# A change to a kernel

A Trainium2 kernel in Tile. Each change is traced through the code before it is run; then its result is given, and at the end why.

## The inputs

From the reference program:

~~~python
D_MODEL = 2048
BATCH = 1
SEQ = 1024
DEPTH = 1
N_GROUPS = 4
GROUP_W = D_MODEL // N_GROUPS
D_MIX = N_GROUPS * GROUP_W
N_IN_BLOCKS = 15
CONV_W = 3
HG_HEADS = 4
HG_DK = GROUP_W // HG_HEADS
HG_CHUNK = 64
F_FLOOR = 1e-30
DA_HEADS = 4
DA_DV = GROUP_W // DA_HEADS
DA_DQK = DA_DV // 2
Q_BLOCK = 128
MASK_VALUE = -1e30
SG_CHUNK = 128
SG_GROUPS = 4
SG_CH = GROUP_W // SG_GROUPS
PLE_DIM = 256
ALPHA = (2 * DEPTH) ** 0.25
BETA = (8 * DEPTH) ** -0.25
LN_EPS = 1e-5
RMS_EPS = 1e-6
kernel_name = "hybrid_parallel_groups_conv_hgrn2_diffattn_sgu"
_first_inputs = setup_inputs
_narrow_inputs = setup_inputs
~~~

The reference program's inputs, by name, type and shape:

~~~text
x: float32 [1, 1024, 2048]
p: float32 [1, 1, 1024, 256]
w_in: float32 [1, 2048, 7680]
conv_w: float32 [1, 3, 512]
hgrn_lb: float32 [1, 512]
hgrn_norm_g: float32 [1, 512]
diff_lambda: float32 [1, 4, 64]
diff_norm_g: float32 [1, 512]
sg_ln_g: float32 [1, 512]
sg_ln_b: float32 [1, 512]
sg_w: float32 [1, 4, 128, 128]
sg_b: float32 [1, 4, 128]
w_out: float32 [1, 2048, 2048]
ln_g: float32 [1, 2048]
ln_b: float32 [1, 2048]
w_pe: float32 [1, 256, 2048]
w_pg: float32 [1, 2048, 2048]
~~~

## The kernel

This version passes the check below. Parts that the changes do not touch are left out, as marked.

~~~python
import math
from contextlib import ExitStack
import concourse.bass as bass
import concourse.tile as tile
from concourse import mybir
from concourse._compat import with_exitstack
F32 = mybir.dt.float32
F32R = mybir.dt.float32r
U8 = mybir.dt.uint8
AF = mybir.ActivationFunctionType
ALU = mybir.AluOpType
AX = mybir.AxisListType
PSUM = bass.MemoryType.PSUM
P = 128
SEQ = 1024
D = 2048
H = 512
NK = D // P
# ... lines 19 to 23 left out
MASKED = -1e30
LN_EPS = 1e-5
RMS_EPS = 1e-6
QK_SCALE = 64 ** -0.5
LEVELS = (1, 2, 4, 8, 16, 32, 64)
MASKED_LEVELS = 5
A_B, A_C, A_X, B_Q, B_F, B_I, C_Q, C_K, C_V, D_U, D_V, G_A, G_B, G_C, G_D = range(15)
@with_exitstack
def trunk_kernel(
# ... lines 33 to 44 left out
    sg_wT: bass.AP,
    ln_rows: bass.AP,
    masks: bass.AP,
    tri: bass.AP,
    out: bass.AP,
):
    nc = tc.nc
    V, S, G, T = nc.vector, nc.scalar, nc.gpsimd, nc.tensor
    const = ctx.enter_context(tc.tile_pool(name="const", bufs=1))
# ... lines 54 to 60 stand in the diff
    y_dram = [tc.dram_tile([P, SEQ], F32, name=f"y_dram{k}") for k in range(NK)]
# ... lines 62 to 70 stand in the diff
    hg_g = lambda j: chan_sb[:, 16 + j : 17 + j]
    nhalf = const.tile([P, 8], F32, name="nhalf")
    V.memset(nhalf, -0.5)
    S.copy(nhalf[:, 0:1], nhalf[:, 1:2])
    idle = const.tile([P, P], mybir.dt.bfloat16, name="idle")
    V.memset(idle, 0.0)
    for r in range(46):
        ps_idle = mx.tile([P, P], F32, tag="mx", name="ps_idle")
        T.matmul(ps_idle, lhsT=idle, rhs=idle, start=True, stop=True)
    lbt = const.tile([P, 4, 4], F32, name="lbt")
    lb_max, lb_e, lb, one_lb = lbt[:, 0], lbt[:, 1], lbt[:, 2], lbt[:, 3]
    da_g = const.tile([P, 4], F32, name="da_g")
# ... lines 83 to 89 stand in the diff
        S.activation(lb_e, lb_e, AF.Exp)
        V.tensor_copy(one_lb, lb_e)
        V.reciprocal(one_lb, one_lb)
        V.tensor_tensor(lb_e, lb_e, one_lb, op=ALU.mult)
        V.tensor_copy(lb, lb_e)
# ... lines 95 to 103 stand in the diff
        V.tensor_tensor(lamp, lamw[:, 0::2, :], lamw[:, 1::2, :], op=ALU.mult)
        V.tensor_reduce(lamt[:, 0:2], lamp, axis=AX.X, op=ALU.add)
        S.activation(lamt[:, 2:4], lamt[:, 0:2], AF.Exp)
        V.tensor_tensor(lamt[:, 5:6], lamt[:, 3:4], lamt[:, 2:3], op=ALU.subtract)
        V.tensor_scalar_add(neg_lam, lamt[:, 5:6], -LAM_INIT)
    queue = []
    def step():
        while queue:
            if next(queue[0], queue) is not queue:
                return
            queue.pop(0)
    def drain():
        while queue:
            step()
    early = lambda: tc.high_priority(offset=4000)
    hs = lambda t, h: t[:, h * H : (h + 1) * H]
    ch = lambda t: t.rearrange("p (c t) -> p c t", t=P)
# ... lines 121 to 127 stand in the diff
    )
    sums_dram = {
# ... lines 130 to 144 stand in the diff
    t1_dram = [tc.dram_tile([P, SEQ], F32, name=f"t1_{g}") for g in range(NG)]
    nx_dram = {n: [tc.dram_tile([P, 2, H], F32, name=f"{n}_{q}") for q in range(4)] for n in ("N1", "N4")}
    def w_raw(g, r, c):
        t = rpool.tile([P, SEQ], F32, tag="raw", name=f"b{r}{c}_{g}")
        src = w_in[col(g, c), 2 * (r - 1) : 2 * r]
        nc.sync.dma_start(t.rearrange("p (q w) -> p q w", q=2), src.rearrange("q p w -> p q w"))
        return t
    def w_split(raw):
        hi = wpool.tile([P, SEQ], F32R, tag="wh", name="wh")
        lo = wpool.tile([P, SEQ], F32R, tag="wl", name="wl")
        split(raw, hi, lo)
        return hi, lo
    def products(ps, w, xc, start, stop, every=0):
        (wh, wl), (xh, xl) = w, xc
        for k in range(8):
            c = slice(k * P, (k + 1) * P)
            for i3, (w_, x_) in enumerate(((wh, xh), (wh, xl), (wl, xh))):
                T.matmul(
# ... lines 163 to 167 left out
                    skip_group_check=True,
# ... lines 169 to 175 left out
    with tc.tile_pool(name="first", bufs=1) as first:
        sm = lambda name: first.tile([P, 2, H], F32, tag="sm", bufs=4, name=name)
        def x_build(what):
            with early():
                hi, lo = ([act.tile([P, 4, H], F32R, tag="act", name=f"{what}{i}{g}") for g in range(2)] for i in "hl")
# ... lines 181 to 202 left out
        def w_sums(name, w_src, rows1, rows2, kk):
            src = lambda r, c: w_src[2 * c - 2 : 2 * c, (rows1, rows2)[r - 1][kk]].rearrange("n p w -> p n w")
            d = {t: sums_dram[name][t][kk] for t in ("t1", "t2", "t3", "t4")}
            b22, b12, b11 = (got(f"s{r}{c}", src(r, c)) for r, c in ((2, 2), (1, 2), (1, 1)))
            yield
            put(ALU.add, d["t3"], b22, b22, b12)
            put(ALU.add, d["t1"], b12, b12, b11)
            put(ALU.add, d["t2"], b11, b11, b22)
            b21 = got("s21", src(2, 1))
            yield
            put(ALU.add, d["t4"], b21, b21, b11)
        b, chain, evs = {}, {}, {}
        def first_w(what, g):
            with early():
                if what == "P1":
                    b[g] = {"11": w_raw(g, 1, 1)}
                    return w_split(b[g]["11"])
# ... lines 220 to 232 stand in the diff
                return w_split(b[g].pop("t3" if what == "P7" else "t4"))
        def first_product(what, g, w=None):
            w = w or first_w(what, g)
            if what == "P1":
                chain[g] = pp.tile([P, H], F32, tag="pp", name=f"a{g}")
            ps = chain[g]
            products(ps, w, xs[{"P1": "A11", "P6": "S2", "P7": "S3", "P4": "A22"}[what]], what == "P1", True)
            if what in ("P1", "P7"):
                evs[g] = epool.tile([P, 2, H], F32, tag="e", name=f"ev{g}")
            S.copy(evs[g][:, {"P1": 0, "P6": 1, "P7": 1, "P4": 0}[what], :], ps)
            if what in ("P6", "P4"):
                i = 0 if what == "P6" else 1
                nc.scalar.dma_start(stash[g][:, i : i + 3 : 2, :], evs[g])
        ax = lambda n, dt=F32R: first.tile([P, 4, H], dt, tag="ax", bufs=4, name=n)
# ... lines 247 to 295 left out
        queue.extend([x_sums(q) for q in range(4)] + [w_sums(*HALVES[0], kk) for kk in range(8)])
        for g in range(5, NG):
            first_product("P1", g)
            step()
            if g == NG - 1:
                x_build("N1")
            first_product("P7", g - 1)
            first_product("P6", g)
            if g == NG - 1:
                x_build("A12")
            first_product("P4", g - 1)
        first_product("P7", NG - 1)
# ... lines 308 to 319 stand in the diff
            return wt(("W", "x1")[turns[0] % 2])
        bank = lambda n: pp.tile([P, H], F32, tag="pp", name=n)
        def second_w(g, what):
            with early():
                if what == "t1":
                    t = rpool.tile([P, SEQ], F32, tag="raw", name=f"t1_{g}")
                    nc.sync.dma_start(t, t1_dram[g])
                else:
                    t = w_raw(g, 2, int(what))
                return w_split(t)
        es, pbs = {}, {}
        def second(g):
            if g < NG:
                with early():
                    es[g] = e = [epool.tile([P, SEQ], F32, tag="e", name=f"e{c}_{g}") for c in range(2)]
                    for c in (1, 0):
                        src = stash[g][:, 2 * c : 2 * c + 2, :]
# ... lines 337 to 340 left out
            if g > 0:
                pb, f = pbs.pop(g - 1), es.pop(g - 1)
                products(pb, second_w(g - 1, "2"), xs["N4"], False, True, 2)
                V.tensor_tensor(hs(f[1], 0), pb, hs(f[1], 0), op=ALU.subtract)
                done[g - 1](f)
            if g < NG:
                pc = bank(f"c{g}")
                products(pc, second_w(g, "1"), xs["A12"], True, True, 2)
                V.tensor_tensor(hs(e[0], 0), hs(e[0], 0), pc, op=ALU.add)
        h_dram = {(b, j): tc.dram_tile([P, SEQ], F32, name=f"h{b}_{j}") for b in (C_K, C_V, C_Q, B_F, B_I, B_Q, D_V, D_U) for j in range(4)}
        def keep(b, j, e):
            nc.sync.dma_start(h_dram[b, j], e)
        def back(b, j, t):
            nc.gpsimd.dma_start(t, h_dram[b, j])
            return t
        def transpose_to(dst, src):
            for b in range(2):
# ... lines 358 to 367 stand in the diff
            ss = small.tile([P, 8], F32, tag="ss", name="ss")
            V.tensor_reduce(ss, sq, axis=AX.X, op=ALU.add)
            V.tensor_scalar(ss, ss, 1.0 / P, RMS_EPS, op0=ALU.mult, op1=ALU.add)
            rstd = small.tile([P, 8], F32, tag="rstd", name="rstd")
            G.tensor_tensor(rstd, ss, nhalf, op=ALU.pow)
            V.tensor_tensor(o, o, rstd.unsqueeze(2).broadcast_to([P, 8, P]), op=ALU.mult)
        def finish(o, norm, gt, y, kb):
            gt, y = ch(gt), ch(y)
            for b in range(2):
                ps = mx.tile([P, 4, P], F32, tag="mx", name="yt")
                for c in range(4):
                    T.transpose(ps[:, c, :], o[:, 4 * b + c, :], ident)
                c4 = slice(4 * b, 4 * b + 4)
# ... lines 381 to 389 left out
        def chan_a(j, e):
            z, y = e
            V.tensor_tensor(z, z, y, op=ALU.mult)
            V.tensor_scalar_mul(y, z, conv_w(2, j))
            V.scalar_tensor_tensor(y[:, 1:], z[:, :-1], conv_w(1, j), y[:, 1:], op0=ALU.mult, op1=ALU.add)
            V.scalar_tensor_tensor(y[:, 2:], z[:, :-2], conv_w(0, j), y[:, 2:], op0=ALU.mult, op1=ALU.add)
            nc.sync.dma_start(ya_dram[j], y)
        def gate_a(j, e):
            y = epool.tile([P, SEQ], F32, tag="e", name=f"ya{j}")
            nc.sync.dma_start(y, ya_dram[j])
            V.tensor_tensor(y, y, e[0], op=ALU.mult)
            S.activation(e[1], e[1], AF.Silu)
            V.tensor_tensor(y, y, e[1], op=ALU.mult)
            nc.sync.dma_start(y_dram[j], y)
        def turned(t, e):
            transpose_to(ch(t), ch(e))
            return ch(t)
        def unit_b(j):
            k, f, qt, lw = wt("k1"), back(B_F, j, wt("l1")), back(B_Q, j, wt("q1")), wtE()
            iv = back(B_I, j, wtE())
            yield
# ... lines 411 to 417 stand in the diff
            S.activation(lw, lw, AF.Ln)
            S.activation(f, f, AF.Ln, scale=1.0 / SPLIT)
            V.tensor_tensor(f, f, lw, op=ALU.add)
            yield
            vtok = turned(wt("vt"), iv)
            yield
            yield from mix_b(j, k, f, qt, vtok)
        def mix_b(j, kt, lt, qt, vtok):
            at = ch(wt("a1"))
            G.memset(at, 0.0)
# ... lines 428 to 430 left out
                    psg = mx.tile([P, 8, m], F32, tag="mx", name="gram")
# ... lines 432 to 445 left out
                    psg = mx.tile([P, 4, P], F32, tag="mx", name="gram")
# ... lines 447 to 454 left out
            for li, m in enumerate(LEVELS):
# ... lines 456 to 459 left out
                if m == 1:
                    S.activation(sg(e)[:, :, 0, :], sg(lt)[:, :, 1, :], AF.Exp, scale=0.5)
                    S.activation(sg(e)[:, :, 1, :], sg(lt)[:, :, 1, :], AF.Exp, scale=-0.5)
                    rs, ls = wtV(), wtV()
                    V.tensor_tensor(sg(rs)[:, :, 0, :], sg(qt)[:, :, 0, :], sg(e)[:, :, 1, :], op=ALU.mult)
                    V.tensor_tensor(sg(rs)[:, :, 1, :], sg(qt)[:, :, 1, :], sg(e)[:, :, 0, :], op=ALU.mult)
                    V.tensor_tensor(ls, kt, e, op=ALU.mult)
                else:
                    V.tensor_tensor(sg(e)[:, :, 0, :], cl, sg(lt)[:, :, 0, :], op=ALU.subtract)
                    S.activation(sg(e)[:, :, 0, :], sg(e)[:, :, 0, :], AF.Exp)
                    S.activation(sg(e)[:, :, 1, :], sg(lt)[:, :, 1, :], AF.Exp)
                    ls = rs = wtV()
                    V.tensor_tensor(sg(ls)[:, :, 0, :], sg(kt)[:, :, 0, :], sg(e)[:, :, 0, :], op=ALU.mult)
                    V.tensor_tensor(sg(ls)[:, :, 1, :], sg(qt)[:, :, 1, :], sg(e)[:, :, 1, :], op=ALU.mult)
# ... lines 474 to 479 stand in the diff
            S.activation(e, e, AF.Exp)
            V.tensor_tensor(kt, kt, e, op=ALU.mult)
            S.activation(lt, lt, AF.Exp)
            V.tensor_tensor(qt, qt, lt, op=ALU.mult)
            yield
            yield
            ktok = ch(wtV())
            transpose_to(ktok, ch(kt))
            o = ch(wtE())
            yield
            state = None
            for b in range(2):
                psu = mx.tile([P, 4, P], F32, tag="mx", name="upd")
                for c in range(4 if b == 0 else 3):
                    T.matmul(psu[:, c, :], lhsT=ktok[:, 4 * b + c, :], rhs=vtok[:, 4 * b + c, :], start=True, stop=True)
                pso = mx.tile([P, 4, P], F32, tag="mx", name="hgo")
                for c in range(4):
                    cg = 4 * b + c
                    T.matmul(pso[:, c, :], lhsT=at[:, cg, :], rhs=vtok[:, cg, :], start=(c == 0), stop=False)
# ... lines 499 to 505 stand in the diff
                        V.scalar_tensor_tensor(
                            nxt, state, ch(lt)[:, cg, P - 1 : P], psu[:, c, :], op0=ALU.mult, op1=ALU.add
                        )
                    state = nxt
                    states.append(state)
                yield
                for c in range(4):
                    cg = 4 * b + c
                    if cg > 0:
                        T.matmul(pso[:, c, :], lhsT=ch(qt)[:, cg, :], rhs=states[c], start=False, stop=(c == 3))
                S.copy(o[:, 4 * b : 4 * b + 4, :], pso)
            gt = gate_back("v1", 4 + j)
            rms(o, wtV())
            for _ in range(8):
                yield
            finish(o, hg_g(j), gt, wt("o"), 4 + j)
        def unit_c(j):
            kraw, vraw, qraw = back(C_K, j, wt("o")), back(C_V, j, wtE()), back(C_Q, j, wtE())
            yield
            yield
            kh = [wt(t, dt=F32R) for t in ("l1", "q1")]
            kl = [wt(t, dt=F32R) for t in ("k1", "v1")]
            for mp in range(2):
                own = slice(64 * mp, 64 * mp + 64)
                oth = slice(64 - 64 * mp, 128 - 64 * mp)
                src, hi = kraw[own, :], kh[mp][own, :]
# ... lines 532 to 538 stand in the diff
            qs = [wt(t, dt=F32R) for t in ("a1", "x1")]
            for mp in range(2):
                own = slice(64 * mp, 64 * mp + 64)
                oth = slice(64 - 64 * mp, 128 - 64 * mp)
                src, hi = qraw[own, :], qs[mp][own, :]
                S.copy(hi, src)
                V.tensor_tensor(qs[mp][oth, :], src, hi.bitcast(F32), op=ALU.subtract)
            yield
            yield
            yield
            yield from mix_c(j, kh, kl, qs, vtok)
        def mix_c(j, kh, kl, qs, vtok):
            o = ch(wt("o"))
# ... lines 552 to 558 stand in the diff
                    for pi, (a, b) in enumerate(cuts):
                        psc = mx.tile([P, H], F32, tag="mx", name="sc")
                        tiles.append(psc)
                        lhs = qs[mp][:, i * P : (i + 1) * P]
                        T.matmul(psc[:, : b - a], lhsT=lhs, rhs=kh[mp][:, a:b], start=True, stop=False)
                        T.matmul(psc[:, : b - a], lhsT=lhs, rhs=kl[mp][:, a:b], start=False, stop=True)
                        if b == n:
                            dg = psc[:, b - a - P : b - a]
                            V.tensor_tensor(dg, dg, causal, op=ALU.add)
                        V.tensor_reduce(mxs[:, pi : pi + 1], psc[:, : b - a], axis=AX.X, op=ALU.max)
                    nm = small.tile([P, 1], F32, tag="nm", name="nm")
                    if len(cuts) == 1:
                        V.tensor_scalar_mul(nm, mxs[:, 0:1], -QK_SCALE)
# ... lines 572 to 590 stand in the diff
            def turn(i, a_t):
                at = ch(wtW())
                for b in range((i + 4) // 4):
                    kn = min(4, i + 1 - 4 * b)
# ... lines 595 to 604 stand in the diff
                for kb in range(i + 1):
                    T.matmul(pso, lhsT=at[:, kb, :], rhs=vtok[:, kb, :], start=(kb == 0), stop=(kb == i))
                S.activation(o[:, i, :], pso, AF.Copy, scale=rc[:, 0:1])
            last = None
            for i in range(NCH):
                a_t, rc = scores(i)
                yield
                if last is not None:
# ... lines 613 to 615 left out
                last = (i, turn(i, a_t), rc)
# ... lines 617 to 626 left out
        def values_d(j):
            if not vd:
                vd.extend(wt(t).rearrange("p (c w) -> p c w", c=2) for t in ("v1", "x1", "l1", "k1"))
            e = back(D_V, j, wtE())
            for _ in range(4):
                yield
            for b in range(2):
                ps = mx.tile([P, 4, P], F32, tag="mx", name="tr")
                for c in range(4):
                    T.transpose(ps[:, c, :], ch(e)[:, 4 * b + c, :], ident)
                for i in range(2):
                    S.copy(vd[2 * b + i][:, :, j * P : (j + 1) * P], ps[:, 2 * i : 2 * i + 2, :])
                yield
        def norm_d(ws_bias):
            rows = wt("q1")
            nc.gpsimd.dma_start(rows, sg_rows[0:1, 0 : 2 * H].broadcast_to([P, 2 * H]))
            ln_g, ln_b = rows[:, 0:H], rows[:, H:]
            brow = wt("vt")
            nc.gpsimd.dma_start(brow[:, 0:H], sg_rows[0:1, 2 * H :].broadcast_to([P, H]))
            nc.gpsimd.dma_start(brow[:, H:], sg_wT)
            bias = brow[:, 0:H].rearrange("p (g t) -> p g t", t=P)
            ws = brow[:, H:].rearrange("p (g t) -> p g t", t=P)
            V.tensor_tensor(ws, ws, tril_t.unsqueeze(1).broadcast_to([P, 4, P]), op=ALU.mult)
            ws_bias.extend((ws, bias))
            mv = small.tile([P, 8, 2], F32, tag="mv", name="mv", bufs=1)
            for c in range(8):
                st = small.tile([P, 6], F32, tag="st", name="st")
                V.bn_stats(st, vd[c // 2][:, c % 2, :])
                V.bn_aggr(mv[:, c, :], st)
            rstd = small.tile([P, 8], F32, tag="rstd", name="rstd")
            ve = small.tile([P, 8], F32, tag="ss", name="ve")
            V.tensor_scalar_add(ve, mv[:, :, 1], LN_EPS)
            G.tensor_tensor(rstd, ve, nhalf, op=ALU.pow)
            for c in range(8):
                t = vd[c // 2][:, c % 2, :]
                V.scalar_tensor_tensor(t, t, mv[:, c, 0:1], ln_g, op0=ALU.subtract, op1=ALU.mult)
                V.scalar_tensor_tensor(t, t, rstd[:, c : c + 1], ln_b, op0=ALU.mult, op1=ALU.add)
                yield
        def unit_d(j, ws_bias):
            ws, bias = ws_bias
# ... lines 667 to 671 left out
                ps = mx.tile([P, 4, P], F32, tag="mx", name="sv")
# ... lines 673 to 686 left out
        done, ws_bias = {}, []
        def kept(g, more=()):
            def end(e):
                for (b, j), t in zip(PAIRS[g], e):
                    if b in (G_B, G_C):
                        gate_out(j + 4 * (b == G_B), t)
                    else:
                        if b == D_V:
                            S.activation(t, t, AF.Gelu_apprx_tanh)
                        keep(b, j, t)
                queue.extend(more)
            return end
        def kept_d(j):
            def end(e):
                S.activation(e[0], e[0], AF.Gelu_apprx_tanh)
                S.activation(e[1], e[1], AF.Silu)
                V.tensor_tensor(e[0], e[0], e[1], op=ALU.mult)
# ... lines 704 to 823 stand in the diff
        def onto_z(m, n, ps):
            V.tensor_tensor(z[m][:, n, :], z[m][:, n, :], ps, op=ALU.add)
        def stats_of(ms, ns):
            for m in ms:
                for n in ns:
                    V.bn_stats(stats[m][:, n, :], z[m][:, n, :])
        def evict(ps, put):
            with first_of_all():
                for n, m in pairs:
                    if ps[n] is not None:
                        put(n, m, ps[n][m])
        def pg_sums():
            name, w_src, rows1, rows2 = HALVES[1]
            for kk in range(8):
                ta, tb = (tail.tile([P, 2, 2, H], F32, tag=t, name=f"{t}{kk}") for t in ("lg", "lb"))
                b = {"22": ta[:, 0], "12": ta[:, 1], "11": tb[:, 0], "21": tb[:, 1]}
                for rc, t in b.items():
                    r, c = int(rc[0]), int(rc[1])
                    src = w_src[2 * c - 2 : 2 * c, (rows1, rows2)[r - 1][kk]]
                    nc.gpsimd.dma_start(t, src.rearrange("n p w -> p n w"))
                yield
                yield
                yield
                for t, o, i in (("t3", "22", "12"), ("t1", "12", "11"), ("t2", "11", "22"), ("t4", "21", "11")):
# ... lines 848 to 855 stand in the diff
        evict(psa, lambda n, m, ps: into_z(m, n + 2, ps, ALU.subtract))
        product(ops2, "S3", "t3", psa, cont=True)
        evict(psa, lambda n, m, ps: into_z(4 + m, n + 2, ps, ALU.subtract))
        product(ops2, "A22", "t4", psa, cont=True)
# ... lines 860 to 872 stand in the diff
                mv = tail.tile([P, 2], F32, tag="lnmv", name="lnmv", bufs=8)
                V.bn_aggr(mv, stats[m])
                rstd = tail.tile([P, 2], F32, tag="lnr", name="lnr", bufs=8)
                V.tensor_scalar_add(rstd[:, 0:1], mv[:, 1:2], LN_EPS)
                G.tensor_tensor(rstd[:, 1:2], rstd[:, 0:1], nhalf[:, 0:1], op=ALU.pow)
                mvs.append((mv, rstd))
            for n in range(4):
                for m in range(4):
                    mv, rstd = mvs[m]
                    t = z[4 * h + m][:, n, :]
                    V.scalar_tensor_tensor(t, t, mv[:, 0:1], lg[:, n, :], op0=ALU.subtract, op1=ALU.mult)
                    V.scalar_tensor_tensor(t, t, rstd[:, 1:2], lbias[:, n, :], op0=ALU.mult, op1=ALU.add)
# ... lines 885 to 888 left out
        def turn(h, lag):
            for _ in range(lag):
                yield
            for n in range(4):
                xt[n, h] = act.tile([P, 4, H], F32, tag="act", name=f"xt{n}{h}")
                for m in range(4):
                    ps = mx.tile([P, 4, P], F32, tag="mx", name="xt")
# ... lines 896 to 903 left out
        drain()
# ... lines 905 to 911 left out
        drain()
        held = lambda name: [act.tile([P, 4, H], F32, tag="act", name=f"{name}{n}") for n in range(2)]
# ... lines 914 to 916 left out
        for n in range(2):
# ... lines 918 to 921 left out
            if n == 0:
                drain()
# ... lines 924 to 930 left out
        drain()
        psa = [banks(0), banks(1)]
# ... lines 933 to 950 left out
        def ends(n, sg, half):
            wr, wh, wl = raw_tile("pe"), raw_tile("peh", F32R), raw_tile("pel", F32R)
# ... lines 953 to 960 left out
                ps = mx.tile([P, H], F32, tag="mx", name="pse")
# ... lines 962 to 983 left out
        def n4_build(kk):
            if kk % 4 == 0:
                n4.append([act.tile([P, 4, H], F32R, tag="act", name=f"n4{len(n4)}{i}") for i in range(2)])
            split(ops3.a_comb("N4", kk), *(t[:, kk % 4 : kk % 4 + 2, :] for t in n4[-1]))
        n4_of = lambda kk: [t[:, kk % 4 : kk % 4 + 2, :] for t in n4[kk // 4]]
        for n in range(2):
            psc = [None, None]
            psc[n] = banks(0)
            more = lambda kk: n4_build(kk) if n == 1 and kk % 2 == 0 else step()
# ... lines 993 to 1001 left out
        drain()
def _layout(inputs):
# ... lines 1004 to 1007 left out
    tiles = lambda w: w.reshape(w.shape[0] // P, P, 4, H).transpose(2, 0, 1, 3)
    cols = lambda v: v.reshape(-1, 4, P).transpose(2, 0, 1).reshape(P, -1)
    i, t = np.arange(P)[:, None], np.arange(P)[None, :]
    masks = [((i // (2 * m) == t // (2 * m)) & (i % (2 * m) < m) & (t % (2 * m) >= m)) for m in LEVELS[:MASKED_LEVELS]]
    masks[0] = masks[0] | (i == t)
    tri = [i == t, np.where(t <= i, 0.0, MASKED), i <= t]
# ... lines 1014 to 1031 left out
def kernel(**inputs):
# ... lines 1033 to 1037 left out
    for name, a in _layout(inputs).items():
        a = _np.ascontiguousarray(a)
        arrays[f"in_{name}_dram"] = a
        args.append(
            nc.dram_tensor(f"in_{name}_dram", a.shape, mybir.dt.from_np(a.dtype), kind="ExternalInput").ap()
        )
    args.append(nc.dram_tensor("out_0_dram", (SEQ, D), F32, kind="ExternalOutput").ap())
# ... lines 1045 to 1048 left out
~~~

## The check

Each version is built for the chip and then run in the instruction-level simulator with its race detector on. The run must end, and the outputs must be finite and agree with the reference within bounds. A version can fail by a data race, a semaphore race, a deadlock, NaN or inf, wrong values, a read of memory that it has not written, or a refusal by the build. The simulator fills memory that was never written with NaN and refuses most reads of bytes that still belong to an earlier tile. Tile gives a tile its slot at its first write; tiles of one tag take their slots in the order in which the code first writes them, while other ready work may be reordered; a deadlock over slots is found when the kernel is built.

## Change 1, to the kernel above

~~~diff
--- before.py
+++ after.py
@@ -54,7 +54,7 @@
     small = ctx.enter_context(tc.tile_pool(name="small", bufs=4))
     act = ctx.enter_context(tc.tile_pool(name="act", bufs=12))
     wpool = ctx.enter_context(tc.tile_pool(name="wpool", bufs=2))
-    rpool = ctx.enter_context(tc.tile_pool(name="rpool", bufs=5))
+    rpool = ctx.enter_context(tc.tile_pool(name="rpool", bufs=6))
     epool = ctx.enter_context(tc.tile_pool(name="epool", bufs=5))
     pp = ctx.enter_context(tc.tile_pool(name="pp", bufs=4, space=PSUM))
     mx = ctx.enter_context(tc.tile_pool(name="mx", bufs=4, space=PSUM))
@@ -62,9 +62,7 @@
     ya_dram = [tc.dram_tile([P, SEQ], F32, name=f"ya_dram{k}") for k in range(4)]
     g_dram = [tc.dram_tile([P, SEQ], F32, name=f"g_dram{k}") for k in range(8)]
     xln_dram = [tc.dram_tile([P, D], F32, name=f"xln_dram{m}") for m in range(NCH)]
-    tri_sb = const.tile([P, 3, P], F32, name="tri_sb")
-    ident, causal, tril_t = tri_sb[:, 0, :], tri_sb[:, 1, :], tri_sb[:, 2, :]
-    masks_sb = const.tile([P, MASKED_LEVELS, P], U8, name="masks_sb")
+    ident = const.tile([P, P], F32, name="ident")
     chan_sb = const.tile([P, 24], F32, name="chan_sb")
     conv_w = lambda tap, j: chan_sb[:, 4 * tap + j : 4 * tap + j + 1]
     lb_raw = chan_sb[:, 12:16]
@@ -83,7 +81,7 @@
     lamt = const.tile([P, 8], F32, name="lamt")
     neg_lam = lamt[:, 4:5]
     def small_setup(pool):
-        nc.gpsimd.dma_start(tri_sb, tri)
+        nc.gpsimd.dma_start(ident, tri[:, 0, :])
         nc.gpsimd.dma_start(chan_sb, chan)
         V.tensor_copy(lb_max, lb_raw)
         V.tensor_tensor(lb_e, lb_raw, lb_max, op=ALU.subtract)
@@ -95,9 +93,6 @@
         V.tensor_tensor(lb, lb, lb_e, op=ALU.subtract)
         V.tensor_scalar(one_lb, lb, -1.0, 1.0, op0=ALU.mult, op1=ALU.add)
         V.tensor_scalar_mul(da_g, chan_sb[:, 20:24], 1.0 - LAM_INIT)
-        mask_in = pool.tile([P, MASKED_LEVELS, P], mybir.dt.int32, tag="sm", bufs=4, name="mask_in")
-        nc.gpsimd.dma_start(mask_in, masks)
-        V.tensor_copy(masks_sb, mask_in)
         lamw = pool.tile([P, 4, 64], F32, tag="sm", bufs=4, name="lamw")
         nc.gpsimd.dma_start(lamw, lam_in.broadcast_to([P, 4, 64]))
         lamp = pool.tile([P, 2, 64], F32, tag="sm", bufs=4, name="lamp")
@@ -121,7 +116,7 @@
     def split(raw, hi, lo):
         S.copy(hi, raw)
         V.tensor_tensor(lo, raw, hi.bitcast(F32), op=ALU.subtract)
-    YORD = (2, 1, 3, 0)
+    YORD = (2, 3, 0, 1)
     HALVES = (
         ("o", w_out, [4 * g + k for g in YORD[:2] for k in range(4)], [4 * g + k for g in YORD[2:] for k in range(4)]),
         ("g", w_pg, list(range(8)), list(range(8, 16))),
@@ -130,15 +125,12 @@
         name: {t: [tc.dram_tile([P, 2, H], F32, name=f"{name}{t}_{kk}") for kk in range(8)] for t in ("t1", "t2", "t3", "t4")}
         for name, *_ in HALVES
     }
-    PAIRS = []
-    for j in range(4):
-        PAIRS += [((C_K, j), (C_V, j)), ((C_Q, j), (G_C, j))]
-    for j in range(4):
-        PAIRS += [((B_F, j), (B_I, j)), ((B_Q, j), (G_B, j))]
-    PAIRS += [((D_V, 0), (D_V, 1)), ((D_V, 2), (D_V, 3))]
-    PAIRS += [((D_U, j), (G_D, j)) for j in range(4)]
-    for j in range(4):
-        PAIRS += [((A_C, j), (A_X, j)), ((A_B, j), (G_A, j))]
+    u_c = [[((C_K, j), (C_V, j)), ((C_Q, j), (G_C, j))] for j in range(4)]
+    u_b = [[((B_F, j), (B_I, j)), ((B_Q, j), (G_B, j))] for j in range(4)]
+    u_a = [[((A_C, j), (A_X, j)), ((A_B, j), (G_A, j))] for j in range(4)]
+    u_d = [((D_U, j), (G_D, j)) for j in range(4)]
+    PAIRS = u_c[0] + u_c[1] + [((D_V, 0), (D_V, 1)), ((D_V, 2), (D_V, 3))] + u_d + u_c[2] + u_c[3]
+    PAIRS += u_b[0] + u_a[0] + u_b[1] + u_a[1] + u_b[2] + u_a[2] + u_b[3] + u_a[3]
     NG = len(PAIRS)
     col = lambda g, c: 4 * PAIRS[g][c - 1][0] + PAIRS[g][c - 1][1]
     stash = [tc.dram_tile([P, 4, H], F32, name=f"stash{g}") for g in range(NG)]
@@ -220,13 +212,12 @@
                 if what == "P6":
                     if "11" not in b[g]:
                         b[g]["11"] = w_raw(g, 1, 1)
-                    b11, b12, b22 = b[g]["11"], w_raw(g, 1, 2), w_raw(g, 2, 2)
+                    b11, b12, b22, b21 = b[g]["11"], w_raw(g, 1, 2), w_raw(g, 2, 2), w_raw(g, 2, 1)
                     V.tensor_tensor(b22, b22, b12, op=ALU.add)
                     V.tensor_tensor(b12, b12, b11, op=ALU.add)
                     nc.scalar.dma_start(t1_dram[g], b12)
                     V.tensor_tensor(b11, b11, b22, op=ALU.add)
                     w = w_split(b11)
-                    b21 = w_raw(g, 2, 1)
                     V.tensor_tensor(b21, b21, b11, op=ALU.add)
                     b[g] = {"t3": b22, "t4": b21}
                     return w
@@ -308,12 +299,109 @@
         x_build("N4")
         first_product("P4", NG - 1)
         drain()
+    ys = {}
+    first_of_all = lambda: tc.high_priority(offset=8000)
+    raw_tile = lambda name, dt=F32: rpool.tile([P, 2, H], dt, tag="raw", name=name)
+    etile = lambda name, dt=F32: epool.tile([P, 2, H], dt, tag="e", name=name)
+    USES = {
+        "S2": ("11", "21", "22"), "S3": ("11", "21"), "N1": ("21", "22"), "N4": ("11", "12", "21", "22"),
+        **{f"A{rc}": (rc,) for rc in ("11", "12", "21", "22")},
+    }
+    class Operands:
+        def __init__(self, name, w_src, rows1, rows2, a):
+            self.name, self.w, self.rows, self.a = name, w_src, (rows1, rows2), a
+            self.dram = sums_dram[name]
+        def b(self, what, kk, n=None):
+            s = raw_tile(what)
+            if what[0] == "b":
+                r, c = int(what[1]), int(what[2])
+                k = self.rows[r - 1][kk]
+                if n is None:
+                    nc.sync.dma_start(s, self.w[2 * c - 2 : 2 * c, k].rearrange("n p w -> p n w"))
+                else:
+                    nc.sync.dma_start(s, self.w[2 * c - 2 + n, k : k + 2].rearrange("k p w -> p k w"))
+            else:
+                src = self.dram[what]
+                if n is None:
+                    nc.sync.dma_start(s, src[kk])
+                else:
+                    for i in range(2):
+                        nc.sync.dma_start(s[:, i, :], src[kk + i][:, n, :])
+            return s
+        def a_comb(self, what, kk):
+            a = {rc: self.a(int(rc[0]), int(rc[1]), kk) for rc in USES[what]}
+            if what[0] == "A":
+                src = a[what[1:]]
+            else:
+                src = etile("at")
+                if what == "S3":
+                    V.tensor_tensor(src, a["11"], a["21"], op=ALU.subtract)
+                else:
+                    V.tensor_tensor(src, a["21"], a["22"], op=ALU.subtract)
+                if what in ("S2", "N4"):
+                    V.tensor_tensor(src, src, a["11"], op=ALU.subtract)
+                if what == "N4":
+                    V.tensor_tensor(src, src, a["12"], op=ALU.add)
+            return src
+        def a_split(self, what, kk):
+            hi, lo = etile("ah", F32R), etile("al", F32R)
+            split(self.a_comb(what, kk), hi, lo)
+            return hi, lo
+        def b_split(self, raw):
+            hi = wpool.tile([P, 2, H], F32R, tag="wh", name="th")
+            lo = wpool.tile([P, 2, H], F32R, tag="wl", name="tl")
+            split(raw, hi, lo)
+            return hi, lo
+    def product(ops, a, b, ps, n=None, more=lambda kk: None, cont=False, a_kept=None):
+        for kk in range(8):
+            with early():
+                if n is None:
+                    wh, wl = ops.b_split(ops.b(b, kk))
+                elif kk % 2 == 0:
+                    wh, wl = ops.b_split(ops.b(b, kk, n))
+                if kk % 2 == 0:
+                    ah, al = ops.a_split(a, kk) if a_kept is None else a_kept(kk)
+            for nn in (0, 1) if n is None else (n,):
+                wi = nn if n is None else kk % 2
+                for m in range(4):
+                    t = slice(m * P, (m + 1) * P)
+                    for i3, (l, w) in enumerate(((ah, wh), (al, wh), (ah, wl))):
+                        T.matmul(
+                            ps[nn][m],
+                            lhsT=l[:, kk % 2, t],
+                            rhs=w[:, wi, :],
+                            start=(not cont and kk == 0 and i3 == 0),
+                            stop=(kk == 7 and i3 == 2),
+                            skip_group_check=True,
+                        )
+            more(kk)
+            step()
+    def banks(n):
+        pool, tag = ((pp, "pp"), (mx, "mx"))[n]
+        return [pool.tile([P, H], F32, tag=tag, name=f"tk{n}{m}") for m in range(4)]
+    pairs = [(n, m) for n in range(2) for m in range(4)]
+    ops2 = Operands(
+        *HALVES[0],
+        lambda r, c, kk: ys[YORD[2 * (c - 1) + kk // 4], r - 1][:, kk % 4 : kk % 4 + 2, :],
+    )
+    xt = {}
+    ops3 = Operands(
+        *HALVES[1],
+        lambda r, c, kk: xt[2 * (c - 1) + kk // 4, r - 1][:, kk % 4 : kk % 4 + 2, :],
+    )
     with tc.tile_pool(name="work", bufs=1) as work:
         wt = lambda tag, shape=(P, SEQ), dt=F32, bufs=None: work.tile(
             list(shape), dt, tag=tag, name=tag, **({} if bufs is None else {"bufs": bufs})
         )
         wtE = lambda dt=F32: wt("E", dt=dt, bufs=2)
         wtW = lambda dt=F32: wt("W", dt=dt)
+        tri_sb = wt("tri", (P, 2, P))
+        causal, tril_t = tri_sb[:, 0, :], tri_sb[:, 1, :]
+        masks_sb = wt("masks", (P, MASKED_LEVELS, P), U8)
+        nc.sync.dma_start(tri_sb, tri[:, 1:, :])
+        mask_in = wt("k1", (P, MASKED_LEVELS, P), mybir.dt.int32)
+        nc.sync.dma_start(mask_in, masks)
+        G.tensor_copy(masks_sb, mask_in)
         turns = [0]
         def wtV():
             turns[0] += 1
@@ -358,10 +446,7 @@
                 ps = mx.tile([P, 4, P], F32, tag="mx", name="tr")
                 for c in range(4):
                     T.transpose(ps[:, c, :], src[:, 4 * b + c, :], ident)
-                if b == 0:
-                    S.copy(dst[:, 4 * b : 4 * b + 4, :], ps)
-                else:
-                    V.tensor_copy(dst[:, 4 * b : 4 * b + 4, :], ps)
+                S.copy(dst[:, 4 * b : 4 * b + 4, :], ps)
         def rms(o, sq):
             sq = ch(sq)
             G.tensor_tensor(sq, o, o, op=ALU.mult)
@@ -411,7 +496,7 @@
             yield
             S.activation(k, f, AF.Sigmoid, scale=-1.0)
             S.activation(f, f, AF.Sigmoid)
-            V.tensor_scalar_mul(k, k, one_lb[:, j : j + 1])
+            S.activation(k, k, AF.Copy, scale=one_lb[:, j : j + 1])
             V.tensor_scalar(f, f, one_lb[:, j : j + 1], lb[:, j : j + 1], op0=ALU.mult, op1=ALU.add)
             V.tensor_scalar_max(lw, f, SPLIT)
             V.tensor_scalar(f, f, F_FLOOR, SPLIT, op0=ALU.max, op1=ALU.min)
@@ -474,6 +559,7 @@
                 V.tensor_tensor(sg(lt)[:, :, 1, :], sg(lt)[:, :, 1, :], cl, op=ALU.add)
                 yield
                 yield
+                yield
                 gram(li, m, ls, rs)
             e = wtE()
             V.tensor_tensor(ch(e), ch(lt)[:, :, P - 1 : P].broadcast_to([P, 8, P]), ch(lt), op=ALU.subtract)
@@ -499,7 +585,7 @@
                 states = [state]
                 for c in range(4 if b == 0 else 3):
                     cg = 4 * b + c
-                    nxt = small.tile([P, P], F32, tag="state", name="state", bufs=4)
+                    nxt = wt("state", (P, P), bufs=4)
                     if cg == 0:
                         V.tensor_copy(nxt, psu[:, c, :])
                     else:
@@ -532,7 +618,7 @@
                 S.copy(hi, src)
                 S.copy(kh[mp][oth, :], src)
                 V.tensor_tensor(kl[mp][own, :], src, hi.bitcast(F32), op=ALU.subtract)
-                V.tensor_tensor(kl[mp][oth, :], src, hi.bitcast(F32), op=ALU.subtract)
+                S.copy(kl[mp][oth, :], kl[mp][own, :].bitcast(F32))
             yield
             vtok = turned(wt("vt"), vraw)
             yield
@@ -552,7 +638,8 @@
             def scores(i):
                 n = (i + 1) * P
                 cuts = [(0, n)] if n <= H else [(0, n // 2), (n // 2, n)]
-                es, sums = [], []
+                es = []
+                sm = small.tile([P, 2, 2], F32, tag="sm", name="sm")
                 for mp in range(2):
                     tiles = []
                     mxs = small.tile([P, 2], F32, tag="mxs", name="mxs")
@@ -572,19 +659,16 @@
                     else:
                         V.tensor_scalar(nm, mxs[:, 0:1], mxs[:, 1:2], -QK_SCALE, op0=ALU.max, op1=ALU.mult)
                     e = wtE()
-                    sm = small.tile([P, 2], F32, tag="sm", name="sm")
                     for pi, (a, b) in enumerate(cuts):
                         S.activation(
-                            e[:, a:b], tiles[pi][:, : b - a], AF.Exp, bias=nm, scale=QK_SCALE, accum_out=sm[:, pi : pi + 1]
+                            e[:, a:b], tiles[pi][:, : b - a], AF.Exp, bias=nm, scale=QK_SCALE, accum_out=sm[:, mp, pi : pi + 1]
                         )
-                    if len(cuts) == 2:
-                        V.tensor_tensor(sm[:, 0:1], sm[:, 0:1], sm[:, 1:2], op=ALU.add)
                     es.append(e)
-                    sums.append(sm[:, 0:1])
+                if len(cuts) == 2:
+                    V.tensor_tensor(sm[:, :, 0], sm[:, :, 0], sm[:, :, 1], op=ALU.add)
                 rc = small.tile([P, 4], F32, tag="rc", name="rc")
-                V.reciprocal(rc[:, 0:1], sums[0])
-                V.reciprocal(rc[:, 1:2], sums[1])
-                V.scalar_tensor_tensor(rc[:, 2:3], sums[0], neg_lam, rc[:, 1:2], op0=ALU.mult, op1=ALU.mult)
+                V.reciprocal(rc[:, 0:2], sm[:, :, 0])
+                V.scalar_tensor_tensor(rc[:, 2:3], sm[:, 0, 0:1], neg_lam, rc[:, 1:2], op0=ALU.mult, op1=ALU.mult)
                 a_t = es[0]
                 V.scalar_tensor_tensor(a_t[:, :n], es[1][:, :n], rc[:, 2:3], a_t[:, :n], op0=ALU.mult, op1=ALU.add)
                 return a_t, rc
@@ -595,10 +679,7 @@
                     pst = mx.tile([P, 4, P], F32, tag="mx", name="att")
                     for c in range(kn):
                         T.transpose(pst[:, c, :], ch(a_t)[:, 4 * b + c, :], ident)
-                    if b == 0:
-                        S.copy(at[:, 4 * b : 4 * b + kn, :], pst[:, :kn, :])
-                    else:
-                        V.tensor_copy(at[:, 4 * b : 4 * b + kn, :], pst[:, :kn, :])
+                    S.copy(at[:, 4 * b : 4 * b + kn, :], pst[:, :kn, :])
                 return at
             def values(i, at, rc):
                 pso = mx.tile([P, P], F32, tag="mx", name="pv")
@@ -704,120 +785,44 @@
                 keep(D_U, j, e[0])
                 queue.append(unit_d(j, ws_bias))
             return end
-        for j in range(8):
-            done[2 * j] = kept(2 * j)
-            done[2 * j + 1] = kept(2 * j + 1, [(unit_c, unit_b)[j // 4](j % 4)])
-        done[16] = kept(16, [values_d(0), values_d(1)])
-        done[17] = kept(17, [values_d(2), values_d(3), norm_d(ws_bias)])
-        for j in range(4):
-            done[18 + j] = kept_d(j)
-            done[22 + 2 * j] = lambda e, j=j: chan_a(j, e)
-            done[23 + 2 * j] = lambda e, j=j: gate_a(j, e)
+        for g, ((blk, j), _) in enumerate(PAIRS):
+            if blk in (C_K, B_F):
+                done[g] = kept(g)
+            elif blk in (C_Q, B_Q):
+                done[g] = kept(g, [(unit_c if blk == C_Q else unit_b)(j)])
+            elif blk == D_V:
+                done[g] = kept(g, [values_d(j), values_d(j + 1)] + ([norm_d(ws_bias)] if j == 2 else []))
+            elif blk == D_U:
+                done[g] = kept_d(j)
+            else:
+                done[g] = lambda e, f=chan_a if blk == A_C else gate_a, j=j: f(j, e)
         for g in range(NG + 1):
             second(g)
+        def y_in(g, h):
+            ys[g, h] = act.tile([P, 4, H], F32, tag="act", name=f"y{g}{h}")
+            for kk in range(4):
+                nc.sync.dma_start(ys[g, h][:, kk, :], y_dram[4 * g + kk][:, h * H : (h + 1) * H])
+        while len(queue) > 1:
+            step()
+        for h in range(2):
+            for g in YORD[:2]:
+                y_in(g, h)
+        psa = [banks(0), None]
+        product(ops2, "A11", "b11", psa, n=0)
         drain()
-        ys = {}
-        for g in YORD:
-            for h in range(2):
-                ys[g, h] = act.tile([P, 4, H], F32, tag="act", name=f"y{g}{h}")
-                for kk in range(4):
-                    nc.sync.dma_start(ys[g, h][:, kk, :], y_dram[4 * g + kk][:, h * H : (h + 1) * H])
+        for h in (1, 0):
+            for g in YORD[2:]:
+                y_in(g, h)
     with tc.tile_pool(name="tail", bufs=1, reuse_waits="tile") as tail:
-        first_of_all = lambda: tc.high_priority(offset=8000)
-        raw_tile = lambda name, dt=F32: rpool.tile([P, 2, H], dt, tag="raw", name=name)
         act2 = lambda name: tail.tile([P, 4, H], F32, tag="act2", bufs=4, name=name)
-        etile = lambda name, dt=F32: epool.tile([P, 2, H], dt, tag="e", name=name)
-        USES = {
-            "S2": ("11", "21", "22"), "S3": ("11", "21"), "N1": ("21", "22"), "N4": ("11", "12", "21", "22"),
-            **{f"A{rc}": (rc,) for rc in ("11", "12", "21", "22")},
-        }
-        class Operands:
-            def __init__(self, name, w_src, rows1, rows2, a):
-                self.name, self.w, self.rows, self.a = name, w_src, (rows1, rows2), a
-                self.dram = sums_dram[name]
-            def b(self, what, kk, n=None):
-                s = raw_tile(what)
-                if what[0] == "b":
-                    r, c = int(what[1]), int(what[2])
-                    k = self.rows[r - 1][kk]
-                    if n is None:
-                        nc.sync.dma_start(s, self.w[2 * c - 2 : 2 * c, k].rearrange("n p w -> p n w"))
-                    else:
-                        nc.sync.dma_start(s, self.w[2 * c - 2 + n, k : k + 2].rearrange("k p w -> p k w"))
-                else:
-                    src = self.dram[what]
-                    if n is None:
-                        nc.sync.dma_start(s, src[kk])
-                    else:
-                        for i in range(2):
-                            nc.sync.dma_start(s[:, i, :], src[kk + i][:, n, :])
-                return s
-            def a_comb(self, what, kk):
-                a = {rc: self.a(int(rc[0]), int(rc[1]), kk) for rc in USES[what]}
-                if what[0] == "A":
-                    src = a[what[1:]]
-                else:
-                    src = etile("at")
-                    if what == "S3":
-                        V.tensor_tensor(src, a["11"], a["21"], op=ALU.subtract)
-                    else:
-                        V.tensor_tensor(src, a["21"], a["22"], op=ALU.subtract)
-                    if what in ("S2", "N4"):
-                        V.tensor_tensor(src, src, a["11"], op=ALU.subtract)
-                    if what == "N4":
-                        V.tensor_tensor(src, src, a["12"], op=ALU.add)
-                return src
-            def a_split(self, what, kk):
-                hi, lo = etile("ah", F32R), etile("al", F32R)
-                split(self.a_comb(what, kk), hi, lo)
-                return hi, lo
-            def b_split(self, raw):
-                hi = wpool.tile([P, 2, H], F32R, tag="wh", name="th")
-                lo = wpool.tile([P, 2, H], F32R, tag="wl", name="tl")
-                split(raw, hi, lo)
-                return hi, lo
-        def product(ops, a, b, ps, n=None, more=lambda kk: None, cont=False, a_kept=None):
-            for kk in range(8):
-                with early():
-                    if n is None:
-                        wh, wl = ops.b_split(ops.b(b, kk))
-                    elif kk % 2 == 0:
-                        wh, wl = ops.b_split(ops.b(b, kk, n))
-                    if kk % 2 == 0:
-                        ah, al = ops.a_split(a, kk) if a_kept is None else a_kept(kk)
-                for nn in (0, 1) if n is None else (n,):
-                    wi = nn if n is None else kk % 2
-                    for m in range(4):
-                        t = slice(m * P, (m + 1) * P)
-                        for i3, (l, w) in enumerate(((ah, wh), (al, wh), (ah, wl))):
-                            T.matmul(
-                                ps[nn][m],
-                                lhsT=l[:, kk % 2, t],
-                                rhs=w[:, wi, :],
-                                start=(not cont and kk == 0 and i3 == 0),
-                                stop=(kk == 7 and i3 == 2),
-                                skip_group_check=True,
-                            )
-                more(kk)
-                step()
-        def banks(n):
-            pool, tag = ((pp, "pp"), (mx, "mx"))[n]
-            return [pool.tile([P, H], F32, tag=tag, name=f"tk{n}{m}") for m in range(4)]
-        pairs = [(n, m) for n in range(2) for m in range(4)]
-        ops2 = Operands(
-            *HALVES[0],
-            lambda r, c, kk: ys[YORD[2 * (c - 1) + kk // 4], r - 1][:, kk % 4 : kk % 4 + 2, :],
-        )
-        xt = {}
-        ops3 = Operands(
-            *HALVES[1],
-            lambda r, c, kk: xt[2 * (c - 1) + kk // 4, r - 1][:, kk % 4 : kk % 4 + 2, :],
-        )
         z = [None] * 8
         def z_in(i):
-            m = i // 2 + 4 * (i % 2)
-            z[m] = act2(f"z{m}") if m < 4 else act.tile([P, 4, H], F32, tag="act", name=f"z{m}")
-            nc.sync.dma_start(z[m].rearrange("p n w -> p (n w)"), x[m * P : (m + 1) * P, :])
+            for k in (2 * i, 2 * i + 1):
+                h, c, m = k // 8, k // 4 % 2, k // 8 * 4 + k % 4
+                if c == 0:
+                    z[m] = act2(f"z{m}") if m < 4 else act.tile([P, 4, H], F32, tag="act", name=f"z{m}")
+                src = x[m * P : (m + 1) * P, 2 * c * H : 2 * (c + 1) * H].rearrange("p (n w) -> p n w", w=H)
+                nc.sync.dma_start(z[m][:, 2 * c : 2 * c + 2, :], src)
         stats = [tail.tile([P, 4, 6], F32, tag=f"stats{m}", name="stats") for m in range(8)]
         def into_z(m, n, ps, op):
             V.scalar_tensor_tensor(z[m][:, n, :], z[m][:, n, :], ALPHA, ps, op0=ALU.mult, op1=op)
@@ -848,8 +853,8 @@
                     tc.keep_in_program_order(V.tensor_tensor(b[o], b[o], b[i], op=ALU.add))
                     nc.gpsimd.dma_start(sums_dram[name][t][kk], b[o])
                 yield
-        psa = [banks(0), banks(1)]
-        product(ops2, "A11", "b11", psa, more=z_in)
+        psa[1] = banks(1)
+        product(ops2, "A11", "b11", psa, n=1, more=z_in)
         queue.append(pg_sums())
         evict(psa, lambda n, m, ps: into_z(m, n, ps, ALU.add))
         product(ops2, "S2", "t2", psa, cont=True)
@@ -860,13 +865,14 @@
         evict(psa, lambda n, m, ps: into_z(4 + m, n, ps, ALU.add))
         stats_of(range(4, 8), (0, 1))
         psb = [banks(0), banks(1)]
+        product(ops2, "N1", "t1", psb)
+        evict(psb, lambda n, m, ps: onto_z(4 + m, n + 2, ps))
+        stats_of(range(4, 8), (2, 3))
+        drain()
         lg = tail.tile([P, 4, H], F32, tag="lg", name="lg")
         lbias = tail.tile([P, 4, H], F32, tag="lb", name="lbias")
         nc.sync.dma_start(lg.rearrange("p n w -> p (n w)"), ln_rows[0:1, :].broadcast_to([P, D]))
         nc.sync.dma_start(lbias.rearrange("p n w -> p (n w)"), ln_rows[1:2, :].broadcast_to([P, D]))
-        product(ops2, "N1", "t1", psb)
-        evict(psb, lambda n, m, ps: onto_z(4 + m, n + 2, ps))
-        stats_of(range(4, 8), (2, 3))
         def norm(h):
             mvs = []
             for m in range(4 * h, 4 * h + 4):
~~~

### Trace

**Step 1. The hunks, in order.**
- `rpool` goes from 5 to 6 buffers of tag `raw` (4096 bytes each).
- In `const`, `tri_sb` and `masks_sb` give way to `ident` [P, P]. `small_setup` loads `tri[:, 0, :]` and drops the mask load.
- `YORD` becomes (2, 3, 0, 1), and `PAIRS` is reordered.
- In P6, `b21` is loaded earlier.
- The Strassen helpers move above the `work` pool, and `causal`, `tril_t` and `masks_sb` move into it.
- `transpose_to`, `turn` and `unit_b` move some work to ScalarE. `mix_b` gains a `yield`. `state` moves from `small` to `work`.
- `kl[mp][oth]` becomes a copy, and `sm` becomes [P, 2, 2].
- `done` is built by block. Half of the A11 product runs inside `work`.
- `z_in` loads halves, `psa[1]` is taken later, and `lg`/`lbias` come after N1 and a drain.

**Step 2. Space.** Is there room for the sixth `raw` buffer? Per partition:
- `act` 12 × 8192 = 98304; `wpool` 4 × 4096 = 16384; `rpool` 24576; `epool` 20480. Sum 159744.
- The SBUF page of the Trainium skill gives about 208 KiB usable, so about 53,000 bytes remain.
- `first`: `sm` 16384 + `ax` 32768 = 49152.
- `work`: nine 4096-byte tags (o, v1, x1, l1, k1, q1, vt, a1, W) and two `E` make 45056. Adding `tri` 1024, `masks` 640 and `state` 2048 gives 48768.
- `tail`: `act2` 32768, `lg` and `lb` 16384, `stats` 768, `lnmv` and `lnr` about 512. Sum 50432.
- `const` (ident 512, idle 256, chan 96 and small ones) is about 1050. The printed `small` tags come to about 1000.

The largest total is about 159744 + 50432 + 2050 = 212226, under the limit by some 600 bytes. Against the old version the growth in `first` and `tail` is 4096 − 1024 − 640 − 2048 = 384 bytes. Tiles in left-out lines cannot be counted, so a small risk stays.

**Step 3. Constants.** Who writes `ident` before a transpose reads it? `nc.gpsimd.dma_start(ident, tri[:, 0, :])` does, and `_layout` puts `i == t` at index 0. `tri[:, 1:, :]` is [P, 2, P], holding the causal rows and then `i <= t`, so `tri_sb[:, 0, :]` is causal and `tri_sb[:, 1, :]` is the tril mask. `mask_in` is 5 × 128 × 4 = 2560 bytes in tag `k1`, which holds 4096. `G.tensor_copy(masks_sb, mask_in)` touches only SBUF, so the no-PSUM rule for GpSimd is kept, and values 0 and 1 survive the cast. The next `k1` tile is first written after it in code order and waits for the copy. The readers of `causal` and `tril_t` that are printed all stand inside `work`.

**Step 4. `raw` slots.** Can the earlier `b21` block? At `first_product("P6", g)`, `t3` of g−1 has already been consumed by P7. Live are `t4` of g−1, b11, b12, b22 and b21, five of six. If priority pulls the loads ahead of P7, `t3` makes six, and P7's split of `t3` needs none of the later tiles. The peak rose by one and so did the buffers. The first groups' order is left out.

**Step 5. Group order and queue.** The pairs number 4 + 2 + 4 + 4 + 16 = 30, as before. `col`, `stash` and `done` all index through `PAIRS`. Trips: g=0 (C_K,0) gives `kept`; g=1 (C_Q,0) queues `unit_c(0)`; g=4 (D_V,0) queues values 0 and 1; g=5 queues values 2 and 3 and `norm_d`; g=6 to 9 are `kept_d`; g=29 (A_B,3) is `gate_a`, with `f` and `j` bound as defaults. Does `vd`, held in v1, x1, l1 and k1 across units, now collide with `unit_c(2)`? The queue runs only `queue[0]` and pops it at its end, and `unit_d(3)` is queued before `unit_c(2)`, so `vd` has its last reader by then.

**Step 6. Mixing units.** In `scores`, with one cut only `sm[:, mp, 0]` is written and only `sm[:, :, 0]` is read. With two cuts all four columns are written before the add. `rc[:, 0:2]` gets both reciprocals, and `rc[:, 2:3]` is the same product as before, so no unwritten column is read.

`S.copy(kl[mp][oth, :], kl[mp][own, :].bitcast(F32))` copies the residual written on the line above; the residual is already rounded, so the values match. It moves between 64-partition halves as the neighbouring `S.copy(kh[mp][oth, :], src)` does.

`AF.Copy` with a [P, 1] scale multiplies per partition. ScalarE may read PSUM, so the copies out of `ps` and `pst` are legal. `state` needs four slots: in b=1 the carried state and three new ones, exactly `bufs=4`.

**Step 7. The early half product.** Are `y_dram[8..15]` written when `y_in` runs? `while len(queue) > 1: step()` leaves at most the last queued unit. The last append is at (B_Q,3), so that unit is `unit_b(3)`, which writes index 7. Groups C (8–11) and D (12–15) are complete in code, and Tile tracks the DRAM tiles.

`a("11")` reads `ys[YORD[kk // 4], 0]`, that is groups 2 and 3, both loaded. With n=0, kk=0 loads `w[0, 8:10]`, kk=2 `w[0, 10:12]`, kk=6 `w[0, 14:16]`; odd kk reuse that pair through `wi = 1`. `HALVES` uses the same `YORD`, so weight rows and operands agree, `w_sums` included.

**Step 8. Slots and banks there.** `psa[0]` takes the four `pp` banks, which only `second` used earlier, while `unit_b(3)` steps inside `product` on `mx`. Do those two block each other? They share neither PSUM tag nor `work` tile; `ah` and `al` come from `epool`. `banks(1)` is taken after `drain()`. `act`: A12 and N4 hold eight, four `ys` fill twelve; the other `ys` follow when second's operands are released, then four `z`. Eight plus four is twelve.

The n=1 pass starts only its own banks with `start=True`. S2 then continues all eight with `cont=True`; on the PSUM page's account a start clears only its own bank, so `psa[0]` keeps its sum.

**Step 9. `z_in` and the normalisation rows.** i=0 gives k=0,1: m=0,1, columns 0–1023. i=2 gives k=4,5: m=0,1, columns 1024–2047. i=4 gives m=4,5 new. i=7 gives k=14,15: m=6,7, second half. All 16 halves are loaded, and each tile is created at c=0.

`pg_sums` uses tags `lg` and `lb`. It yields 4 × 8 = 32 times; S2, S3, A22 and N1 give 32 steps, and `drain()` finishes it before `lg` is made. The order over those single slots is therefore plain, and `lg` precedes `norm`.

**Step 10. Forecast.** No fault was followed to a failure. The riskiest new access is the A11 read of `ys` before the queue is empty; `while len(queue) > 1` with `unit_b(3)` last closes it. What remains is the narrow space total in `tail` and slot behaviour in left-out lines. The version is expected to pass.

Verdict before the run: it passes the check (chance of passing: 85 in 100).

### Result

The version passed the check. It also gave the right result on a Trainium2 chip.

## Why change 1 passed

A near version deadlocked:

~~~text
DeadlockException: Deadlock detected!
Tile l1_5355 (needed by I-5359, InstTensorCopy from kernel.py::618) is waiting for a slot of tag 'l1' (without tag= or offset=, a tile's tag is its name) of pool 'work' (bufs=1); all of that tag's slots are held by l1_4914.
Tile x1_5405 (needed by I-5408, InstTensorCopy from kernel.py::630) is waiting for a slot of tag 'x1' (without tag= or offset=, a tile's tag is its name) of pool 'work' (bufs=1); all of that tag's slots are held by x1_4913.
[cut]
~~~

From that version to this one:

~~~diff
--- before.py
+++ after.py
@@ -130,6 +130,6 @@
     u_a = [[((A_C, j), (A_X, j)), ((A_B, j), (G_A, j))] for j in range(4)]
     u_d = [((D_U, j), (G_D, j)) for j in range(4)]
-    PAIRS = [((D_V, 0), (D_V, 1)), ((D_V, 2), (D_V, 3))] + u_c[0] + u_d[:2] + u_c[1] + u_d[2:] + u_c[2]
-    PAIRS += u_a[0] + u_c[3] + u_a[1] + u_b[0] + u_b[1] + u_a[2] + u_b[2] + u_b[3] + u_a[3]
+    PAIRS = u_c[0] + u_c[1] + [((D_V, 0), (D_V, 1)), ((D_V, 2), (D_V, 3))] + u_d + u_c[2] + u_c[3]
+    PAIRS += u_b[0] + u_a[0] + u_b[1] + u_a[1] + u_b[2] + u_a[2] + u_b[3] + u_a[3]
     NG = len(PAIRS)
     col = lambda g, c: 4 * PAIRS[g][c - 1][0] + PAIRS[g][c - 1][1]
~~~

The riskiest place is the new group order. `values_d` takes `v1`, `x1`, `l1` and `k1` and keeps them in `vd` until the last `unit_d`, while `unit_c` and `unit_b` write `l1`, `x1`, `k1` and `v1` too; in `work` each has one slot. The rule, from the code and the message: no other unit may first write those tags between `values_d(0)` and the end of `unit_d(3)`.

`PAIRS = u_c[0] + u_c[1] + [((D_V, 0), (D_V, 1)), ((D_V, 2), (D_V, 3))] + u_d + u_c[2] + u_c[3]` keeps it. The queue runs only `queue[0]` and pops it when it ends. `unit_c(0)` and `unit_c(1)` are queued before the D units, and `unit_c(2)` after all four `unit_d`.

The near version put the D_V pairs first, then `u_c[0] + u_d[:2] + u_c[1] + u_d[2:]`. There `unit_c(0)` ran between `norm_d` and the first `unit_d`. The message shows an `InstTensorCopy` waiting for `l1`, and another for `x1`, each slot held by one earlier tile. By the hunk header `+618`, lines 618 and 630 are the two `S.copy(hi, src)` lines of `unit_c`, which first write `kh[0]` in `l1` and `qs[1]` in `x1`. The holders `x1_4913` and `l1_4914` are numbered in the order in which `values_d` makes its `vd` tiles. The held tiles could be released only after `unit_d` read them, and that stood behind `unit_c` in the queue.

The trace in hindsight. The forecast was right. Step 5 decided it: it names `vd` in v1, x1, l1 and k1 and closes the collision by the queue order, which is what the near version broke. Step 9's count holds: the last `yield` of `pg_sums` is indented outside the loop over the four sums, so a trip yields 3 + 1 = 4 times and eight trips 32 times. Step 8 is false in one clause: `second` was not the only earlier user of the `pp` banks, since `first_product` takes `chain[g]` from `pp` too. That use ends before `work` opens, so the step's conclusion stands. Step 2's total rested on left-out tiles, and step 4 on the unseen order of the first groups; the successful build and run settle both doubts, as well as the `act` slots of step 8.

To carry over. When a change reorders queued work units, list the single-slot tags that one unit keeps for a later unit, and check that no unit queued between the two first writes any of them.
